# Four feed-forward blocks with convolution and pooling mixers, norms, state outputs

A Trainium2 kernel in raw Bass, and a series of changes to it. Each change is traced through the code, then its result is given.

The kernel runs four feed-forward blocks, a convolution mixer (`mixer_a`) and a pooling mixer (`mixer_c`) over 288 token columns, with RMS norms between them, and it also stores the new convolution and pooling states. The sync engine streams weight chunks into a ring of four `w_raw` slots. The scalar engine makes the high part `w_hi`, GpSimd makes the remainder `w_lo`, and the tensor engine forms each weight product from three matmuls on high and low parts. The vector engine scales, gates, convolves, pools and adds residuals, using PSUM banks and the shared `mix` buffer as scratch. Ordering between engines is by hand-written semaphores, mostly one count per kind of event; vector steps that depend on one another wait on such a count or on `own`, through `mark` and `settle`.

## The inputs

The reference program's inputs, by name, type and shape:

~~~text
x_prompt: float32 [1, 256, 1024]
x_sample: float32 [8, 4, 1024]
state_conv_a: float32 [1, 8, 30, 512]
state_conv_b: float32 [1, 8, 2, 512]
state_pool: float32 [1, 8, 15, 1024]
norm_g: float32 [2, 3, 1024]
ffn_w_in: float32 [2, 2, 1024, 5632]
ffn_w_out: float32 [2, 2, 2816, 1024]
mix_w_in: float32 [1, 1024, 2560]
conv_a_w: float32 [1, 31, 512]
conv_a_b: float32 [1, 512]
ln_a_g: float32 [1, 512]
ln_a_b: float32 [1, 512]
conv_b_w: float32 [1, 3, 512]
mix_w_out: float32 [1, 1024, 1024]
pool_w: float32 [1, 4, 256, 256]
pool_b: float32 [1, 1024]
pool_scale: float32 [1, 1024]
final_norm_g: float32 [1024]
~~~

## The kernel

This version passes the check below.

~~~python
from contextlib import ExitStack
import concourse.bass as bass
from concourse import mybir
F32 = mybir.dt.float32
F32R = mybir.dt.float32r
ALU = mybir.AluOpType
ACT = mybir.ActivationFunctionType
P = 128
PROMPT, SEQS, STEP = 256, 8, 4
T = PROMPT + SEQS * STEP
D = 1024
KD = D // P
DFF = 2816
KF = DFF // P
DA = 512
KA = DA // P
TAPS_A, TAPS_B = 31, 3
HA, HB, HC = TAPS_A - 1, TAPS_B - 1, 15
WINDOWS = (2, 4, 8, 16)
EPS = 1e-6
RING, SLOT = 4, 2048
UNITS = KF // 2
IN_CHUNKS = 2 * UNITS
QUARTERS = 4
Q_SPLIT = ((0, 6), (6, 12), (12, 18), (18, 22))
OUT_CHUNKS = QUARTERS * len(Q_SPLIT)
FFN_CHUNKS = IN_CHUNKS + OUT_CHUNKS
A_UNITS = 10
A_CHUNKS = A_UNITS + 4
FFN_BASE = (0, FFN_CHUNKS + A_CHUNKS, 2 * FFN_CHUNKS + A_CHUNKS, 3 * FFN_CHUNKS + A_CHUNKS + 1)
A_BASE = FFN_CHUNKS
C_BASE = 3 * FFN_CHUNKS + A_CHUNKS
CHUNKS = C_BASE + 1 + FFN_CHUNKS
SPLIT_NORMS = (0, 1, 2, 3, 5)
FFN_NORM = (0, 2, 3, 5)
NEXT_NORM = (1, 3, 4, 6)
SUM_STEPS = KD - 1
SUM_BANK, STAT_BANK, R_BANK = 3, 4, 2
A_OUT_BANK = (3, 0, 1, 2, 4, 5, 6, 7)
LN_BANK = (4, 5, 7, 4)
PC_G, PC_WA, PC_BA, PC_LG, PC_LB, PC_WB, PC_PB, PC_PS = 0, 56, 180, 184, 188, 192, 204, 212
PARAMS = 220
def out_bank(m):
    return 4 + m % 4
def build(nc, a):
    ctx = ExitStack()
    with ctx:
        def sb(name, shape, dt=F32):
            return ctx.enter_context(nc.sbuf_tensor(name, shape, dt))
        def sem(name):
            return ctx.enter_context(nc.semaphore(name))
        w_raw = sb("w_raw", [P, RING, SLOT])
        w_hi = sb("w_hi", [P, RING, SLOT], F32R)
        w_lo = sb("w_lo", [P, RING, SLOT], F32R)
        x = sb("x", [P, KD, T])
        x_hi = sb("x_hi", [P, KD, T], F32R)
        x_lo = sb("x_lo", [P, KD, T], F32R)
        h_hi = sb("h_hi", [P, KF, T], F32R)
        h_lo = sb("h_lo", [P, KF, T], F32R)
        scaled = sb("scaled", [P, 2, T])
        acted = sb("acted", [P, 2, T])
        squares = sb("squares", [P, 2, T])
        rms = sb("rms", [P, T])
        r = sb("r", [P, T])
        square_sum = sb("square_sum", [P, T])
        ones = sb("ones", [P, P])
        eps = sb("eps", [P, 1])
        par = sb("par_sb", [P, PARAMS])
        count_i = sb("count_i", [P, HC], mybir.dt.int32)
        inv_count = sb("inv_count", [P, len(WINDOWS), HC])
        head = sb("head", [P, 2, HC])
        mix = sb("mix", [P, 5760])
        psum = ctx.enter_context(nc.psum_tensor("psum", [P, 8, 512], F32))
        ea_w, eb_w = HA + PROMPT + SEQS * (HA + STEP), HB + PROMPT + SEQS * (HB + STEP)
        ext_a = mix[:, 0:KA * ea_w].rearrange("p (i n) -> p i n", i=KA)
        eb0 = KA * ea_w
        ext_b = mix[:, eb0:eb0 + KA * eb_w].rearrange("p (i n) -> p i n", i=KA)
        y0 = eb0 + KA * eb_w
        y_a = mix[:, y0:y0 + KA * T].rearrange("p (i n) -> p i n", i=KA)
        y_b = mix[:, y0 + KA * T:y0 + 2 * KA * T].rearrange("p (i n) -> p i n", i=KA)
        ln_sq = y_b
        ec_w = HC + PROMPT + SEQS * (HC + STEP)
        ext_c = mix[:, 0:KD * ec_w].rearrange("p (i n) -> p i n", i=KD)
        win = [mix[:, (KD + 2 * z) * ec_w:(KD + 2 * z + 2) * ec_w].rearrange("p (i n) -> p i n", i=2)
               for z in range(2)]
        y_out = mix[:, 0:KD * T].rearrange("p (i n) -> p i n", i=KD)
        def prompt_of(ext, i, hist, at, n=PROMPT):
            return ext[:, i, at:at + n]
        def sample_of(ext, i, hist, at, n=STEP):
            s = ext[:, i, hist + PROMPT:hist + PROMPT + SEQS * (hist + STEP)]
            return s.rearrange("p (s n) -> p s n", s=SEQS)[:, :, at:at + n]
        def bank(b, lo=0, hi=T):
            return psum[:, b, lo:hi]
        def sample_cols(ap):
            return ap.rearrange("p (s n) -> p s n", s=SEQS)
        def pcol(c):
            return par[:, c:c + 1]
        w_landed = [sem(f"w_landed{i}") for i in range(RING)]
        w_high = sem("w_high")
        w_low = sem("w_low")
        w_used = sem("w_used")
        x_landed = sem("x_landed")
        par_landed = sem("par_landed")
        hist_ab_landed = sem("hist_ab_landed")
        hist_c_landed = sem("hist_c_landed")
        consts_set = sem("consts_set")
        pads_set = sem("pads_set")
        count_set = sem("count_set")
        x_new = sem("x_new")
        xg_ready = sem("xg_ready")
        x_high = sem("x_high")
        x_low = sem("x_low")
        squared = sem("squared")
        sum_step = sem("sum_step")
        stat_full = sem("stat_full")
        rms_ready = sem("rms_ready")
        r_ready = sem("r_ready")
        pair_full = sem("pair_full")
        gate_scaled = sem("gate_scaled")
        up_scaled = sem("up_scaled")
        gate_acted = sem("gate_acted")
        hid_ready = sem("hid_ready")
        hid_high = sem("hid_high")
        hid_low = sem("hid_low")
        a_gate_scaled = sem("a_gate_scaled")
        a_gate_acted = sem("a_gate_acted")
        a_evacuated = sem("a_evacuated")
        conv_prompt = sem("conv_prompt")
        conv_sample = sem("conv_sample")
        y_ready = sem("y_ready")
        y_high = sem("y_high")
        y_low = sem("y_low")
        ln_sum_full = sem("ln_sum_full")
        ln_centred = sem("ln_centred")
        ln_squared = sem("ln_squared")
        ln_var_full = sem("ln_var_full")
        ln_std_ready = sem("ln_std_ready")
        ln_scaled = sem("ln_scaled")
        a_out_full = sem("a_out_full")
        a_state_out = sem("a_state_out")
        c_h_ready = sem("c_h_ready")
        pooled_ready = sem("pooled_ready")
        pooled_high = sem("pooled_high")
        pooled_low = sem("pooled_low")
        c_out_full = sem("c_out_full")
        c_state_out = sem("c_state_out")
        y_done = sem("y_done")
        out_stored = sem("out_stored")
        own = sem("own")
        block = ctx.enter_context(nc.Block())
        def x_low_count(n, tiles):
            return KD * SPLIT_NORMS.index(n) + tiles
        def x_new_count(n, tiles):
            return KD * (n - 1) + tiles
        @block.sync
        def _(sp):
            def slot_free(c, more=0):
                sp.wait_ge(w_low, c - RING + 1 + more)
            def load(c, dst0, src0, dst1, src1):
                sp.dma_start(dst0, src0).then_inc(w_landed[c % RING], 16)
                sp.dma_start(dst1, src1).then_inc(w_landed[c % RING], 16)
            def load_in(f, c, half, unit):
                w = a["ffn_w_in"][f // 2, f % 2].rearrange("(k p) (g n) -> p k g n", p=P, g=2)
                dst = w_raw[:, c % RING, :].rearrange("p (k g n) -> p k g n", k=4, g=2)
                k = slice(4 * half, 4 * half + 4)
                cols = bass.ds(unit * 2 * P, 2 * P)
                load(c, dst[:, :, 0, :], w[:, k, 0, cols], dst[:, :, 1, :], w[:, k, 1, cols])
            def load_out(f, c, part, quarter):
                w = a["ffn_w_out"][f // 2, f % 2].rearrange("(k p) n -> p k n", p=P)
                k0, k1 = Q_SPLIT[part]
                km = (k0 + k1) // 2
                dst = w_raw[:, c % RING, 0:(k1 - k0) * 2 * P].rearrange("p (k n) -> p k n", n=2 * P)
                cols = bass.ds(quarter * 2 * P, 2 * P)
                load(c, dst[:, 0:km - k0, :], w[:, k0:km, cols], dst[:, km - k0:k1 - k0, :], w[:, km:k1, cols])
            def ffn(f):
                base = FFN_BASE[f]
                for j in range(RING):
                    if f > 0:
                        slot_free(base + j)
                    load_in(f, base + j, j % 2, j // 2)
                with sp.Fori(0, UNITS // 2 - 1) as i:
                    for j in range(RING, 2 * RING):
                        slot_free(base + j, 4 * i)
                        load_in(f, base + j, j % 2, 2 * i + j // 2)
                for j in range(4 * (UNITS // 2), IN_CHUNKS):
                    slot_free(base + j)
                    load_in(f, base + j, j % 2, j // 2)
                base += IN_CHUNKS
                with sp.Fori(0, QUARTERS) as q:
                    for j in range(RING):
                        slot_free(base + j, 4 * q)
                        load_out(f, base + j, j, q)
            def mixer_a():
                w = a["mix_w_in"][0].rearrange("(k p) n -> p k n", p=P)
                for v in range(A_UNITS):
                    c = A_BASE + v
                    slot_free(c)
                    dst = w_raw[:, c % RING, :].rearrange("p (k g n) -> p k g n", k=KD, g=2)
                    if v < 2 * KA:
                        c0 = (0 if v < KA else 3 * DA) + v % KA * P
                        load(c, dst[:, :, 0, :], w[:, :, c0:c0 + P], dst[:, :, 1, :], w[:, :, c0 + DA:c0 + DA + P])
                    else:
                        c0 = 2 * DA + (v - 2 * KA) * 2 * P
                        dst = w_raw[:, c % RING, :].rearrange("p (k n) -> p k n", k=KD)
                        load(c, dst[:, 0:4, :], w[:, 0:4, c0:c0 + 2 * P], dst[:, 4:8, :], w[:, 4:8, c0:c0 + 2 * P])
                w = a["mix_w_out"][0].rearrange("(k p) n -> p k n", p=P)
                for o in range(4):
                    c = A_BASE + A_UNITS + o
                    slot_free(c)
                    k0, c0 = (KA, 0)[o % 2], o // 2 * 512
                    dst = w_raw[:, c % RING, :].rearrange("p (k n) -> p k n", k=KA)
                    load(c, dst[:, 0:2, :], w[:, k0:k0 + 2, c0:c0 + 512],
                         dst[:, 2:4, :], w[:, k0 + 2:k0 + 4, c0:c0 + 512])
            def mixer_c():
                slot_free(C_BASE)
                w = a["pool_w"][0].rearrange("g (k p) n -> p (g k) n", p=P)
                dst = w_raw[:, C_BASE % RING, :].rearrange("p (k n) -> p k n", k=KD)
                load(C_BASE, dst[:, 0:4, :], w[:, 0:4, :], dst[:, 4:8, :], w[:, 4:8, :])
            ffn(0)
            mixer_a()
            ffn(1)
            ffn(2)
            mixer_c()
            ffn(3)
            for m in range(0, KD, 2):
                sp.wait_ge(y_done, m + 2)
                sp.dma_start(a["y_t"][:, m:m + 2, :], y_out[:, m:m + 2, :]).then_inc(out_stored, 16)
            sp.wait_ge(out_stored, 16 * KD // 2)
        @block.gpsimd
        def _(pool):
            pool.memset(ones[:, :], 1.0)
            pool.memset(eps[:, :], EPS).then_inc(consts_set, 1)
            pool.memset(ext_a[:, :, 0:HA], 0.0)
            pool.memset(ext_b[:, :, 0:HB], 0.0).then_inc(pads_set, 1)
            pool.iota(count_i[:, :], pattern=[[1, HC]], base=1, channel_multiplier=0).then_inc(count_set, 1)
            def low(c, n, more=0):
                pool.wait_ge(w_high, c + 1 + more)
                s = c % RING
                pool.tensor_tensor(w_lo[:, s, 0:n], w_raw[:, s, 0:n], w_hi[:, s, 0:n].bitcast(F32),
                                   ALU.subtract).then_inc(w_low, 1)
            def ffn(f):
                base = FFN_BASE[f]
                with pool.Fori(0, UNITS // 2) as i:
                    for j in range(RING):
                        low(base + j, SLOT, 4 * i)
                for j in range(4 * (UNITS // 2), IN_CHUNKS):
                    low(base + j, SLOT)
                base += IN_CHUNKS
                with pool.Fori(0, QUARTERS) as q:
                    for j in range(RING):
                        low(base + j, (Q_SPLIT[j][1] - Q_SPLIT[j][0]) * 2 * P, 4 * q)
            ffn(0)
            for c in range(A_BASE, A_BASE + A_CHUNKS):
                low(c, SLOT)
            ffn(1)
            ffn(2)
            low(C_BASE, SLOT)
            ffn(3)
        def chunk_cols(c):
            for base in FFN_BASE:
                if base + IN_CHUNKS <= c < base + FFN_CHUNKS:
                    k0, k1 = Q_SPLIT[(c - base - IN_CHUNKS) % 4]
                    return (k1 - k0) * 2 * P
            return SLOT
        @block.scalar
        def _(act):
            def high(c, i=None):
                if c >= CHUNKS:
                    return
                more = 0 if i is None else i
                n = chunk_cols(c)
                act.wait_ge(w_landed[c % RING], 32 * (c // RING + 1) + 32 * more)
                if c >= RING:
                    act.wait_ge(w_used, c - RING + 1 + RING * more)
                act.activation(w_hi[:, c % RING, 0:n], w_raw[:, c % RING, 0:n], ACT.Copy).then_inc(w_high, 1)
            def norm_tile(n, m):
                if n in SPLIT_NORMS:
                    act.wait_ge(xg_ready, x_low_count(n, m + 1))
                    b = A_OUT_BANK[m] if n == 2 else out_bank(m)
                    act.activation(x_hi[:, m, :], bank(b), ACT.Copy).then_inc(x_high, 1)
                if n == 0:
                    act.wait_ge(x_landed, 16)
                else:
                    act.wait_ge(x_new, x_new_count(n, m + 1))
                if m == 0 and n == 2:
                    act.wait_ge(x_low, x_low_count(n, 1))
                if m >= 3:
                    act.wait_ge(sum_step, SUM_STEPS * n + m - 2)
                dst = bank(SUM_BANK) if m == 0 else squares[:, m % 2, :]
                act.activation(dst, x[:, m, :], ACT.Square).then_inc(squared, 1)
            def root(n):
                act.wait_ge(stat_full, n + 1)
                act.activation(rms[:, :], bank(STAT_BANK), ACT.Sqrt, bias=eps[:, :],
                               scale=1.0 / D).then_inc(rms_ready, 1)
            def hidden(f, b, z, j, pairs_before):
                act.wait_ge(gate_scaled, pairs_before + 1)
                act.activation(acted[:, z, :], scaled[:, z, :], ACT.Silu).then_inc(gate_acted, 1)
                act.wait_ge(hid_ready, pairs_before + 1)
                act.activation(h_hi[:, j, :], bank(b), ACT.Copy).then_inc(hid_high, 1)
            def hidden_at(f, p, i=None):
                b = 4 * (p // 2 % 2) + 2 * (p % 2)
                if i is None:
                    hidden(f, b, p % 2, p, KF * f + p)
                else:
                    hidden(f, b, p % 2, bass.ds(4 * i + p, 1), 4 * i + (KF * f + p))
            def ffn(f):
                base = FFN_BASE[f]
                high(base + RING)
                root(FFN_NORM[f])
                high(base + RING + 1)
                hidden_at(f, 0)
                hidden_at(f, 1)
                for p in range(2, 4):
                    high(base + RING + p)
                    hidden_at(f, p)
                with act.Fori(0, 3) as i:
                    for p in range(4, 8):
                        high(base + RING + p, i)
                        hidden_at(f, p, i)
                for p in range(16, IN_CHUNKS):
                    high(base + RING + p)
                    hidden_at(f, p)
                base += IN_CHUNKS
                for q in range(QUARTERS):
                    for j in range(3):
                        high(base + 4 * q + j + RING)
                    for m in (2 * q, 2 * q + 1):
                        norm_tile(NEXT_NORM[f], m)
                    high(base + 4 * q + 3 + RING)
            def split_y(k, b):
                act.activation(h_hi[:, k, :], bank(b), ACT.Copy).then_inc(y_high, 1)
            def mixer_a():
                high(A_BASE + RING)
                root(1)
                for v in range(A_UNITS):
                    if v > 0:
                        high(A_BASE + RING + v)
                    if v < KA:
                        act.wait_ge(a_gate_scaled, v + 1)
                        act.activation(acted[:, v % 2, :], scaled[:, v % 2, :], ACT.Sigmoid).then_inc(a_gate_acted, 1)
                    elif v >= 2 * KA:
                        for t in range(2):
                            i = 2 * (v - 2 * KA) + t
                            act.wait_ge(y_ready, i + 1)
                            split_y(KA + i, 2 * (v % 2) + t)
                for i in range(KA):
                    act.wait_ge(ln_centred, i + 1)
                    act.activation(ln_sq[:, i, :], y_a[:, i, :], ACT.Square).then_inc(ln_squared, 1)
                act.wait_ge(ln_var_full, 1)
                act.activation(rms[:, :], bank(5), ACT.Sqrt, bias=eps[:, :], scale=1.0 / DA).then_inc(ln_std_ready, 1)
                for i in range(KA):
                    act.wait_ge(ln_scaled, i + 1)
                    if i == 3:
                        act.wait_ge(y_low, KA + 1)
                    act.activation(bank(LN_BANK[i]), y_a[:, i, :], ACT.Silu, bias=pcol(PC_LB + i),
                                   scale=pcol(PC_LG + i)).then_inc(y_ready, 1)
                    act.wait_ge(y_ready, KA + i + 1)
                    split_y(i, LN_BANK[i])
                high(A_BASE + A_UNITS + RING)
                high(A_BASE + A_UNITS + 1 + RING)
                for m in range(KA):
                    norm_tile(2, m)
                high(A_BASE + A_UNITS + 2 + RING)
                for m in range(KA, KD - 1):
                    norm_tile(2, m)
                norm_tile(2, KD - 1)
                high(A_BASE + A_UNITS + 3 + RING)
            def mixer_a_state():
                act.wait_ge(a_evacuated, 2 * KA)
                act.wait_ge(hist_ab_landed, 16 * 2 * KA)
                for i in range(KA):
                    act.dma_start(a["new_a_prompt"][:, i, :], ext_a[:, i, PROMPT:PROMPT + HA]).then_inc(a_state_out, 16)
                    act.dma_start(a["new_a_sample"][:, i, :, :], sample_of(ext_a, i, HA, STEP, HA)).then_inc(a_state_out, 16)
                    act.dma_start(a["new_b_prompt"][:, i, :], ext_b[:, i, PROMPT:PROMPT + HB]).then_inc(a_state_out, 16)
                    act.dma_start(a["new_b_sample"][:, i, :, :], sample_of(ext_b, i, HB, STEP, HB)).then_inc(a_state_out, 16)
            def mixer_c_history():
                act.wait_ge(a_state_out, 16 * 4 * KA)
                act.wait_ge(y_low, KD)
                for m in range(KD):
                    act.dma_start(sample_of(ext_c, m, HC, 0, HC), a["hist_c"][:, m, :, :]).then_inc(hist_c_landed, 16)
            def mixer_c():
                root(4)
                for m in range(KD):
                    act.wait_ge(pooled_ready, m + 1)
                    act.activation(h_hi[:, m, :], bank(m % 2), ACT.Copy).then_inc(pooled_high, 1)
                    if m % 2 == 1 and m > 1:
                        norm_tile(5, m - 3)
                        norm_tile(5, m - 2)
                norm_tile(5, KD - 2)
                norm_tile(5, KD - 1)
                high(C_BASE + RING)
            def mixer_c_state():
                act.wait_ge(c_h_ready, KD)
                for m in range(KD):
                    act.dma_start(a["new_c_prompt"][:, m, :], ext_c[:, m, PROMPT:PROMPT + HC]).then_inc(c_state_out, 16)
                    act.dma_start(a["new_c_sample"][:, m, :, :], sample_of(ext_c, m, HC, STEP, HC)).then_inc(c_state_out, 16)
            act.dma_start(x[:, :, :], a["x_t"]).then_inc(x_landed, 16)
            act.dma_start(par[:, :], a["par"]).then_inc(par_landed, 16)
            for i in range(KA):
                act.dma_start(sample_of(ext_a, i, HA, 0, HA), a["hist_a"][:, i, :, :]).then_inc(hist_ab_landed, 16)
                act.dma_start(sample_of(ext_b, i, HB, 0, HB), a["hist_b"][:, i, :, :]).then_inc(hist_ab_landed, 16)
            act.wait_ge(consts_set, 1)
            high(0)
            for m in range(4):
                norm_tile(0, m)
            high(1)
            for m in range(4, KD):
                norm_tile(0, m)
            high(2)
            high(3)
            ffn(0)
            mixer_a()
            mixer_a_state()
            ffn(1)
            mixer_c_history()
            ffn(2)
            mixer_c()
            mixer_c_state()
            ffn(3)
            root(6)
            act.wait_ge(c_state_out, 16 * 2 * KD)
        @block.tensor
        def _(pe):
            def product(b, s, col, hi, lo, k, first, last):
                w_h, w_l = w_hi[:, s, col:col + P], w_lo[:, s, col:col + P]
                pe.matmul(bank(b), w_h, hi[:, k, :], start=first, stop=False)
                pe.matmul(bank(b), w_h, lo[:, k, :], start=False, stop=False)
                return pe.matmul(bank(b), w_l, hi[:, k, :], start=False, stop=last)
            def stat(n):
                pe.wait_ge(sum_step, SUM_STEPS * (n + 1))
                pe.matmul(bank(STAT_BANK), ones[:, :], square_sum[:, :], start=True, stop=True).then_inc(stat_full, 1)
            def unit_half(c, banks, half, more=0, before_last=None):
                pe.wait_ge(w_low, c + 1 + more)
                for z in range(4):
                    g, pair = z % 2, z // 2
                    if z == 3 and before_last is not None:
                        before_last()
                    for k in range(4):
                        mm = product(banks + z, c % RING, (2 * k + g) * 2 * P + pair * P, x_hi, x_lo, 4 * half + k,
                                     half == 0 and k == 0, half == 1 and k == 3)
                    if half == 1 and z == 1:
                        mm.then_inc(pair_full, 1)
                mm.then_inc(w_used, 1)
            def ffn(f):
                base, n = FFN_BASE[f], FFN_NORM[f]
                pe.wait_ge(x_low, x_low_count(n, 4))
                unit_half(base, 0, 0, before_last=lambda: pe.wait_ge(sum_step, SUM_STEPS * (n + 1)))
                pe.wait_ge(x_low, x_low_count(n, KD))
                stat(n)
                unit_half(base + 1, 0, 1)
                pe.wait_ge(r_ready, n + 1)
                unit_half(base + 2, 4, 0)
                unit_half(base + 3, 4, 1)
                with pe.Fori(0, UNITS // 2 - 1) as i:
                    for j in range(4, 8):
                        if j % 2 == 0:
                            pe.wait_ge(hid_low, 4 * i + (KF * f + j - 2))
                        unit_half(base + j, 4 * (j // 2 % 2), j % 2, 4 * i)
                pe.wait_ge(hid_low, KF * f + 2 * (UNITS - 2))
                unit_half(base + IN_CHUNKS - 2, 0, 0)
                unit_half(base + IN_CHUNKS - 1, 0, 1)
                base += IN_CHUNKS
                pe.wait_ge(hid_low, KF * f + 2 * (UNITS - 1))
                nn = NEXT_NORM[f]
                with pe.Fori(0, QUARTERS // 2) as i:
                    for q in range(2):
                        if nn in SPLIT_NORMS:
                            pe.wait_ge(x_low, 4 * i + x_low_count(nn, 2 * q - 2))
                        else:
                            pe.wait_ge(x_new, 4 * i + x_new_count(nn, 2 * q - 2))
                        for part, (k0, k1) in enumerate(Q_SPLIT):
                            c = base + 4 * q + part
                            pe.wait_ge(w_low, 8 * i + c + 1)
                            if q == 0 and part == 3:
                                pe.wait_ge(hid_low, KF * (f + 1))
                            for z in range(2):
                                for k in range(k0, k1):
                                    mm = product(4 + 2 * q + z, c % RING, (k - k0) * 2 * P + z * P, h_hi, h_lo, k,
                                                 k == 0, k == KF - 1)
                            mm.then_inc(w_used, 1)
            def mixer_a():
                for v in range(A_UNITS):
                    c = A_BASE + v
                    banks = 2 * (v % 2)
                    if v == 1:
                        stat(1)
                    if v >= 2:
                        pe.wait_ge(a_evacuated, v - 1)
                    pe.wait_ge(w_low, c + 1)
                    for k in range(KD):
                        if v == 0:
                            pe.wait_ge(x_low, x_low_count(1, k + 1))
                        for z in range(2):
                            mm = product(banks + z, c % RING, (2 * k + z) * P, x_hi, x_lo, k, k == 0, k == KD - 1)
                    mm.then_inc(w_used, 1)
                base = A_BASE + A_UNITS
                pe.wait_ge(y_low, KA)
                def part(c, tiles, k_base, first):
                    pe.wait_ge(w_low, c + 1)
                    for m in tiles:
                        for k in range(KA):
                            mm = product(A_OUT_BANK[m], c % RING, k * 512 + m % 4 * P, h_hi, h_lo, k_base + k,
                                         first and k == 0, not first and k == KA - 1)
                        if not first and m % 4 < 3:
                            mm.then_inc(a_out_full, 1)
                    mm.then_inc(w_used, 1)
                part(base, range(KA), KA, True)
                for i in range(KA):
                    pe.wait_ge(conv_prompt, TAPS_A * (i + 1))
                    pe.wait_ge(conv_sample, TAPS_A * (i + 1))
                    mm = pe.matmul(bank(4), ones[:, :], y_a[:, i, :], start=i == 0, stop=i == KA - 1)
                mm.then_inc(ln_sum_full, 1)
                for i in range(KA):
                    pe.wait_ge(ln_squared, i + 1)
                    mm = pe.matmul(bank(5), ones[:, :], ln_sq[:, i, :], start=i == 0, stop=i == KA - 1)
                mm.then_inc(ln_var_full, 1)
                pe.wait_ge(y_low, KD)
                part(base + 1, range(KA), 0, False)
                part(base + 2, range(KA, KD), KA, True)
                part(base + 3, range(KA, KD), 0, False)
            def mixer_c():
                stat(4)
                pe.wait_ge(w_low, C_BASE + 1)
                for g in range(4):
                    pe.wait_ge(pooled_low, 2 * g + 2)
                    if g >= 2:
                        pe.wait_ge(x_low, x_low_count(5, 2 * g - 2))
                    for z in range(2):
                        for k in range(2):
                            mm = product(out_bank(2 * g + z), C_BASE % RING, (2 * g + k) * 2 * P + z * P, h_hi, h_lo,
                                         2 * g + k, k == 0, k == 1)
                    mm.then_inc(c_out_full if g < 3 else w_used, 1)
            ffn(0)
            mixer_a()
            ffn(1)
            ffn(2)
            mixer_c()
            ffn(3)
            stat(6)
        @block.vector
        def _(dve):
            steps = [0]
            def mark(ins):
                steps[0] += 1
                ins.then_inc(own, 1)
            def settle():
                dve.wait_ge(own, steps[0])
            def xg(n, m):
                b = A_OUT_BANK[m] if n == 2 else out_bank(m)
                if n > 0:
                    dve.wait_ge(x_new, x_new_count(n, m + 1))
                elif m >= 4:
                    dve.wait_ge(x_low, m - 3)
                dve.tensor_scalar(bank(b), x[:, m, :], pcol(PC_G + KD * n + m), None, ALU.mult).then_inc(xg_ready, 1)
            def close_tile(n, m):
                if n in SPLIT_NORMS:
                    b = A_OUT_BANK[m] if n == 2 else out_bank(m)
                    dve.wait_ge(x_high, x_low_count(n, m + 1))
                    dve.tensor_tensor(x_lo[:, m, :], bank(b), x_hi[:, m, :].bitcast(F32), ALU.subtract).then_inc(x_low, 1)
                if m > 0:
                    dve.wait_ge(squared, KD * n + m + 1)
                    if m > 1:
                        dve.wait_ge(sum_step, SUM_STEPS * n + m - 1)
                    dst = square_sum[:, :] if m == KD - 1 else bank(SUM_BANK)
                    dve.tensor_tensor(dst, bank(SUM_BANK), squares[:, m % 2, :], ALU.add).then_inc(sum_step, 1)
            def inverse(n, dst):
                dve.wait_ge(rms_ready, n + 1)
                dve.reciprocal(dst, rms[:, :]).then_inc(r_ready, 1)
                dve.wait_ge(r_ready, n + 1)
            def hidden(f, p, i=0):
                b, z, count = 2 * (p % 4), p % 2, 4 * i + (KF * f + p + 1)
                j = p if isinstance(i, int) else bass.ds(4 * i + p, 1)
                if p % 2 == 0:
                    dve.wait_ge(pair_full, 2 * i + (UNITS * f + p // 2 + 1))
                else:
                    dve.wait_ge(w_used, 4 * i + (FFN_BASE[f] + p + 1))
                dve.tensor_tensor(scaled[:, z, :], bank(b), r[:, :], ALU.mult).then_inc(gate_scaled, 1)
                dve.tensor_tensor(bank(b + 1), bank(b + 1), r[:, :], ALU.mult).then_inc(up_scaled, 1)
                dve.wait_ge(gate_acted, count)
                dve.wait_ge(up_scaled, count)
                dve.tensor_tensor(bank(b), bank(b + 1), acted[:, z, :], ALU.mult).then_inc(hid_ready, 1)
                dve.wait_ge(hid_high, count)
                dve.tensor_tensor(h_lo[:, j, :], bank(b), h_hi[:, j, :].bitcast(F32), ALU.subtract).then_inc(hid_low, 1)
            def ffn(f):
                inverse(FFN_NORM[f], r[:, :])
                with dve.Fori(0, UNITS // 2) as i:
                    for p in range(4):
                        hidden(f, p, i)
                for p in range(4 * (UNITS // 2), KF):
                    hidden(f, p)
                n = NEXT_NORM[f]
                for q in range(QUARTERS):
                    dve.wait_ge(w_used, FFN_BASE[f] + IN_CHUNKS + 4 * (q + 1))
                    for m in (2 * q, 2 * q + 1):
                        dve.scalar_tensor_tensor(out=x[:, m, :], in0=bank(out_bank(m)), scalar=0.5, in1=x[:, m, :],
                                                 op0=ALU.mult, op1=ALU.add).then_inc(x_new, 1)
                        if n in SPLIT_NORMS:
                            xg(n, m)
                    close_tile(n, 2 * q)
                    close_tile(n, 2 * q + 1)
            def glu(v):
                b = 2 * (v % 2)
                dve.wait_ge(w_used, A_BASE + v + 1)
                dve.tensor_tensor(scaled[:, v % 2, :], bank(b + 1), r[:, :], ALU.mult).then_inc(a_gate_scaled, 1)
                mark(dve.tensor_tensor(bank(b), bank(b), r[:, :], ALU.mult))
                dve.wait_ge(a_gate_acted, v + 1)
                settle()
                mark(dve.tensor_tensor(prompt_of(ext_a, v, HA, HA), bank(b, 0, PROMPT), acted[:, v % 2, 0:PROMPT],
                                       ALU.mult))
                dve.tensor_tensor(sample_of(ext_a, v, HA, HA), sample_cols(bank(b, PROMPT, T)),
                                  sample_cols(acted[:, v % 2, PROMPT:T]), ALU.mult).then_inc(a_evacuated, 1)
            def tap_a(i, k):
                n = TAPS_A * i + k
                w = pcol(PC_WA + TAPS_A * i + k)
                for which, src, acc, res in (
                        (conv_prompt, prompt_of(ext_a, i, HA, k), bank(4 + i, 0, PROMPT), y_a[:, i, 0:PROMPT]),
                        (conv_sample, sample_of(ext_a, i, HA, k), sample_cols(bank(4 + i, PROMPT, T)),
                         sample_cols(y_a[:, i, PROMPT:T]))):
                    if k == 0:
                        dve.tensor_scalar(acc, src, w, pcol(PC_BA + i), ALU.mult, ALU.add).then_inc(which, 1)
                    else:
                        dve.wait_ge(which, n)
                        dve.scalar_tensor_tensor(out=res if k == TAPS_A - 1 else acc, in0=src, scalar=w, in1=acc,
                                                 op0=ALU.mult, op1=ALU.add).then_inc(which, 1)
            def conv_b(v):
                i, b = v - KA, 2 * (v % 2)
                dve.wait_ge(w_used, A_BASE + v + 1)
                mark(dve.tensor_tensor(scaled[:, v % 2, :], bank(b), r[:, :], ALU.mult))
                mark(dve.tensor_tensor(bank(b + 1), bank(b + 1), r[:, :], ALU.mult))
                settle()
                mark(dve.tensor_tensor(prompt_of(ext_b, i, HB, HB), bank(b + 1, 0, PROMPT), scaled[:, v % 2, 0:PROMPT],
                                       ALU.mult))
                mark(dve.tensor_tensor(sample_of(ext_b, i, HB, HB), sample_cols(bank(b + 1, PROMPT, T)),
                                       sample_cols(scaled[:, v % 2, PROMPT:T]), ALU.mult))
                last = sample_cols(bank(b + 1, PROMPT, T))
                for k in range(TAPS_B):
                    settle()
                    w = pcol(PC_WB + TAPS_B * i + k)
                    for src, acc, res in (
                            (prompt_of(ext_b, i, HB, k), bank(b + 1, 0, PROMPT), y_b[:, i, 0:PROMPT]),
                            (sample_of(ext_b, i, HB, k), last,
                             sample_cols(y_b[:, i, PROMPT:T]))):
                        if k == 0:
                            ins = dve.tensor_scalar(acc, src, w, None, ALU.mult)
                        else:
                            ins = dve.scalar_tensor_tensor(out=res if k == TAPS_B - 1 else acc, in0=src, scalar=w,
                                                           in1=acc, op0=ALU.mult, op1=ALU.add)
                        if acc is not last or k < TAPS_B - 1:
                            mark(ins)
                ins.then_inc(a_evacuated, 1)
            def gate_b(v):
                dve.wait_ge(a_evacuated, 2 * KA)
                dve.wait_ge(w_used, A_BASE + v + 1)
                for t in range(2):
                    b, i = 2 * (v % 2) + t, 2 * (v - 2 * KA) + t
                    mark(dve.tensor_tensor(bank(b), bank(b), r[:, :], ALU.mult))
                    settle()
                    dve.tensor_tensor(bank(b), bank(b), y_b[:, i, :], ALU.mult).then_inc(y_ready, 1)
                for t in range(2):
                    b, i = 2 * (v % 2) + t, 2 * (v - 2 * KA) + t
                    dve.wait_ge(y_high, i + 1)
                    ins = dve.tensor_tensor(h_lo[:, KA + i, :], bank(b), h_hi[:, KA + i, :].bitcast(F32), ALU.subtract)
                    ins.then_inc(y_low, 1)
            def mixer_a():
                inverse(1, r[:, :])
                dve.wait_ge(pads_set, 1)
                dve.wait_ge(hist_ab_landed, 16 * 2 * KA)
                taps = [(i, k) for i in range(KA) for k in range(TAPS_A)]
                for v in range(A_UNITS):
                    (glu if v < KA else conv_b if v < 2 * KA else gate_b)(v)
                    for _ in range(TAPS_BETWEEN):
                        if taps and taps[0][0] <= v:
                            i, k = taps.pop(0)
                            if k == 0:
                                dve.wait_ge(a_evacuated, i + 1)
                                settle()
                            tap_a(i, k)
                for i, k in taps:
                    if k == 0:
                        dve.wait_ge(a_evacuated, i + 1)
                    tap_a(i, k)
                dve.wait_ge(ln_sum_full, 1)
                for i in range(KA):
                    dve.scalar_tensor_tensor(out=y_a[:, i, :], in0=bank(4), scalar=-1.0 / DA, in1=y_a[:, i, :],
                                             op0=ALU.mult, op1=ALU.add).then_inc(ln_centred, 1)
                dve.wait_ge(ln_std_ready, 1)
                mark(dve.reciprocal(bank(6), rms[:, :]))
                settle()
                for i in range(KA):
                    dve.tensor_tensor(y_a[:, i, :], y_a[:, i, :], bank(6), ALU.mult).then_inc(ln_scaled, 1)
                for i in range(KA):
                    dve.wait_ge(y_high, KA + i + 1)
                    dve.tensor_tensor(h_lo[:, i, :], bank(LN_BANK[i]), h_hi[:, i, :].bitcast(F32),
                                      ALU.subtract).then_inc(y_low, 1)
                def add_out(m):
                    if m % 4 == 3:
                        dve.wait_ge(w_used, A_BASE + A_UNITS + m // 4 * 2 + 2)
                    else:
                        dve.wait_ge(a_out_full, 3 * (m // 4) + m % 4 + 1)
                    dve.tensor_tensor(x[:, m, :], bank(A_OUT_BANK[m]), x[:, m, :], ALU.add).then_inc(x_new, 1)
                    xg(2, m)
                for m in range(KD):
                    add_out(m)
                    if m > 0:
                        close_tile(2, m - 1)
                close_tile(2, KD - 1)
            def mixer_c():
                dve.wait_ge(a_state_out, 16 * 4 * KA)
                mark(dve.memset(ext_c[:, :, 0:HC], 0.0))
                dve.wait_ge(count_set, 1)
                mark(dve.tensor_copy(inv_count[:, 0, :], count_i[:, :]))
                settle()
                for g in (3, 2, 1, 0):
                    mark(dve.tensor_scalar(inv_count[:, g, :], inv_count[:, 0, :], float(WINDOWS[g]), None, ALU.min))
                settle()
                mark(dve.reciprocal(inv_count[:, :, :], inv_count[:, :, :]))
                inverse(4, bank(R_BANK))
                dve.wait_ge(hist_c_landed, 16 * KD)
                for m in range(KD):
                    g = pcol(PC_G + KD * 4 + m)
                    mark(dve.scalar_tensor_tensor(out=prompt_of(ext_c, m, HC, HC), in0=x[:, m, 0:PROMPT], scalar=g,
                                                  in1=bank(R_BANK, 0, PROMPT), op0=ALU.mult, op1=ALU.mult))
                    dve.scalar_tensor_tensor(out=sample_of(ext_c, m, HC, HC), in0=sample_cols(x[:, m, PROMPT:T]),
                                             scalar=g, in1=sample_cols(bank(R_BANK, PROMPT, T)), op0=ALU.mult,
                                             op1=ALU.mult).then_inc(c_h_ready, 1)
                dve.wait_ge(c_h_ready, KD)
                settle()
                def pooled_rest(g):
                    for m in (2 * g, 2 * g + 1):
                        dve.wait_ge(pooled_high, m + 1)
                        dve.tensor_tensor(h_lo[:, m, :], bank(m % 2), h_hi[:, m, :].bitcast(F32),
                                          ALU.subtract).then_inc(pooled_low, 1)
                def residual(g):
                    if g < 3:
                        dve.wait_ge(c_out_full, g + 1)
                    else:
                        dve.wait_ge(w_used, C_BASE + 1)
                    for m in (2 * g, 2 * g + 1):
                        b = bank(out_bank(m))
                        mark(dve.tensor_scalar(b, b, pcol(PC_PB + m), pcol(PC_PS + m), ALU.add, ALU.mult))
                        settle()
                        dve.tensor_tensor(x[:, m, :], b, x[:, m, :], ALU.add).then_inc(x_new, 1)
                        xg(5, m)
                    close_tile(5, 2 * g)
                    close_tile(5, 2 * g + 1)
                for g, w in enumerate(WINDOWS):
                    src, tile, n, z = ext_c, slice(2 * g, 2 * g + 2), 1, 0
                    settle()
                    if g > 0:
                        dve.wait_ge(pooled_ready, 2 * g)
                    while n < w:
                        first = 2 * n - 1
                        mark(dve.tensor_tensor(win[z][:, :, first:ec_w], src[:, tile, first:ec_w],
                                               src[:, tile, first - n:ec_w - n], ALU.add))
                        settle()
                        src, tile, n, z = win[z], slice(0, 2), 2 * n, 1 - z
                    mark(dve.tensor_tensor(head[:, 0, :], src[:, 0, HC:2 * HC], inv_count[:, g, :], ALU.mult))
                    mark(dve.tensor_tensor(head[:, 1, :], src[:, 1, HC:2 * HC], inv_count[:, g, :], ALU.mult))
                    if g > 0:
                        pooled_rest(g - 1)
                        dve.wait_ge(pooled_low, 2 * g)
                    settle()
                    for m in (2 * g, 2 * g + 1):
                        b = m % 2
                        mark(dve.tensor_tensor(bank(b, 0, HC), head[:, b, :], ext_c[:, m, HC:2 * HC], ALU.subtract))
                        mark(dve.scalar_tensor_tensor(out=bank(b, HC, PROMPT), in0=src[:, b, 2 * HC:HC + PROMPT],
                                                      scalar=1.0 / w, in1=ext_c[:, m, 2 * HC:HC + PROMPT],
                                                      op0=ALU.mult, op1=ALU.subtract))
                        dve.scalar_tensor_tensor(out=sample_cols(bank(b, PROMPT, T)), in0=sample_of(src, b, HC, HC),
                                                 scalar=1.0 / w, in1=sample_of(ext_c, m, HC, HC),
                                                 op0=ALU.mult, op1=ALU.subtract).then_inc(pooled_ready, 1)
                    if g > 0:
                        residual(g - 1)
                pooled_rest(3)
                residual(3)
            def final():
                inverse(6, bank(R_BANK))
                dve.wait_ge(c_state_out, 16 * 2 * KD)
                for m in range(KD):
                    dve.scalar_tensor_tensor(out=y_out[:, m, :], in0=x[:, m, :], scalar=pcol(PC_G + KD * 6 + m),
                                             in1=bank(R_BANK), op0=ALU.mult, op1=ALU.mult).then_inc(y_done, 1)
            dve.wait_ge(par_landed, 16)
            dve.wait_ge(x_landed, 16)
            for m in range(4):
                xg(0, m)
            for m in range(4):
                close_tile(0, m)
                xg(0, m + 4)
            for m in range(4, KD):
                close_tile(0, m)
            ffn(0)
            mixer_a()
            ffn(1)
            ffn(2)
            mixer_c()
            ffn(3)
            final()
TAPS_BETWEEN = 9
INPUTS = {
    "x_t": (P, KD, T), "par": (P, PARAMS), "hist_a": (P, KA, SEQS, HA), "hist_b": (P, KA, SEQS, HB),
    "hist_c": (P, KD, SEQS, HC), "ffn_w_in": (2, 2, D, 2 * DFF), "ffn_w_out": (2, 2, DFF, D),
    "mix_w_in": (1, D, 5 * DA), "mix_w_out": (1, D, D), "pool_w": (1, 4, 256, 256),
}
OUTPUTS = {
    "y_t": (P, KD, T), "new_a_prompt": (P, KA, HA), "new_a_sample": (P, KA, SEQS, HA),
    "new_b_prompt": (P, KA, HB), "new_b_sample": (P, KA, SEQS, HB),
    "new_c_prompt": (P, KD, HC), "new_c_sample": (P, KD, SEQS, HC),
}
def kernel(**inputs):
    import numpy as np
    from concourse import bacc
    from concourse.bass_utils import run_bass_kernel_spmd
    g = {k: np.asarray(v) for k, v in inputs.items()}
    def by_partition(v):
        v = v.reshape(*v.shape[:-1], v.shape[-1] // P, P)
        return np.moveaxis(v, -1, 0)
    tokens = np.concatenate([g["x_prompt"].reshape(PROMPT, D), g["x_sample"].reshape(SEQS * STEP, D)])
    par = np.concatenate([
        by_partition(g["norm_g"]).reshape(P, 6 * KD),
        by_partition(g["final_norm_g"]),
        by_partition(g["conv_a_w"][0]).transpose(0, 2, 1).reshape(P, KA * TAPS_A),
        by_partition(g["conv_a_b"][0]), by_partition(g["ln_a_g"][0]), by_partition(g["ln_a_b"][0]),
        by_partition(g["conv_b_w"][0]).transpose(0, 2, 1).reshape(P, KA * TAPS_B),
        by_partition(g["pool_b"][0]), by_partition(g["pool_scale"][0]),
    ], axis=1)
    def history(v):
        return by_partition(v).transpose(0, 3, 1, 2)
    data = {
        "x_t": by_partition(tokens).transpose(0, 2, 1), "par": par,
        "hist_a": history(g["state_conv_a"][0]), "hist_b": history(g["state_conv_b"][0]),
        "hist_c": history(g["state_pool"][0]),
        "ffn_w_in": g["ffn_w_in"], "ffn_w_out": g["ffn_w_out"], "mix_w_in": g["mix_w_in"],
        "mix_w_out": g["mix_w_out"], "pool_w": g["pool_w"],
    }
    data = {k: np.ascontiguousarray(v) for k, v in data.items()}
    nc = bacc.Bacc("TRN2", target_bir_lowering=False, num_devices=1)
    aps = {k: nc.dram_tensor(k, s, F32, kind="ExternalInput").ap() for k, s in INPUTS.items()}
    aps |= {k: nc.dram_tensor(k, s, F32, kind="ExternalOutput").ap() for k, s in OUTPUTS.items()}
    build(nc, aps)
    got = run_bass_kernel_spmd(nc, [data], core_ids=[0]).results[0]
    y = got["y_t"].transpose(2, 1, 0).reshape(T, D)
    def prompt_rows(v):
        return np.ascontiguousarray(v.transpose(2, 1, 0).reshape(1, 1, v.shape[2], -1))
    def sample_rows(v):
        return np.ascontiguousarray(v.transpose(2, 3, 1, 0).reshape(1, SEQS, v.shape[3], -1))
    return (np.ascontiguousarray(y[:PROMPT].reshape(1, PROMPT, D)),
            np.ascontiguousarray(y[PROMPT:].reshape(SEQS, STEP, D)),
            prompt_rows(got["new_a_prompt"]), prompt_rows(got["new_b_prompt"]), prompt_rows(got["new_c_prompt"]),
            sample_rows(got["new_a_sample"]), sample_rows(got["new_b_sample"]), sample_rows(got["new_c_sample"]))
~~~

## The check

Each version is built for the chip and then run in the instruction-level simulator with its race detector on. The run must end, and the outputs must be finite and agree with the reference within bounds. A version can fail by a data race (a PSUM bank conflict among them), a semaphore race, a deadlock, NaN or inf, wrong values, a read of memory that it has not written, or a refusal by the build. The simulator fills memory that was never written with NaN and refuses most reads of bytes that still belong to an earlier tile.

## Change 1, to the kernel above

~~~diff
--- before.py
+++ after.py
@@ -758,7 +758,6 @@
                     mark(dve.tensor_tensor(head[:, 1, :], src[:, 1, HC:2 * HC], inv_count[:, g, :], ALU.mult))
                     if g > 0:
                         pooled_rest(g - 1)
-                        dve.wait_ge(pooled_low, 2 * g)
                     settle()
                     for m in (2 * g, 2 * g + 1):
                         b = m % 2
~~~

The change removes the `pooled_low` wait that followed `pooled_rest(g - 1)` in the vector engine's `mixer_c`, leaving only `settle()` before group `g` is written to `bank(0)` and `bank(1)`. Two things are to be checked: whether the reads of those banks in `pooled_rest(g - 1)` are ordered before the new writes, and whether the tensor engine's reads of `h_lo` remain ordered after its writes.

`pooled_rest(g - 1)` issues two subtractions, each reading `bank(m % 2)` and ending in `.then_inc(pooled_low, 1)`. Neither passes through `mark`, so neither raises `own`. The `settle()` that follows waits only for `own` to reach `steps[0]`, and the last marks in that count are the two `head` multiplies issued before `pooled_rest`. `dve.wait_ge(pooled_high, m + 1)` orders the scalar engine's copy, not this vector read.

For `g` 1, the next instruction, with `m` 2 and `b` 0, writes columns 0 to 14 of `bank(0)`, which the subtraction for `m` 0 reads in full. Where there is no wait on the earlier instruction and no explicit drain, the Trainium skill, page "VectorE: DVE Perf Modes", has an instruction wait for all earlier Vector ones only when it is held by differing start quadrants. Every operand here starts at partition 0. The write is unordered against the read.

On the tensor engine, `pe.wait_ge(pooled_low, 2 * g + 2)` still counts both `h_lo` subtractions of its group, so that read holds. The overwrite of `bank(0)` is the data race.

Verdict: it fails with a data race.

Result: the version failed with a data race.

~~~text
RaceCondition: Single-core race (core 0)
WRITE(psum) without proper synchronization with prior op READ(psum) which is DVE instruction #766, but this WRITE is only synchronized with DVE instructions through #765.
Prior Instruction I-7599 : DVE TensorTensor wait:S[pooled_high]>=1 out=[dt.float32r@h_lo_set:[[6336, 128], [1, 288]]] in=[dt.float32@psum_set:[[4096, 128], [1, 288]], dt.float32@h_hi_set:[[6336, 128], [1, 288]]] op=AluOpType.subtract  update:S[pooled_low]++1
Current Instruction I-7603 : DVE TensorTensor wait:S[own]>=75 out=[dt.float32@psum_set:[[4096, 128], [1, 15]]] in=[dt.float32@head_set:[[30, 128], [1, 15]], dt.float32@mix_set+861:[[5760, 128], [1, 15]]] op=AluOpType.subtract  update:S[own]++1
~~~

## Change 2, to the kernel above

~~~diff
--- before.py
+++ after.py
@@ -174,12 +174,13 @@
                 load(c, dst[:, 0:km - k0, :], w[:, k0:km, cols], dst[:, km - k0:k1 - k0, :], w[:, km:k1, cols])
             def ffn(f):
                 base = FFN_BASE[f]
-                for j in range(RING):
-                    if f > 0:
-                        slot_free(base + j)
-                    load_in(f, base + j, j % 2, j // 2)
-                with sp.Fori(0, UNITS // 2 - 1) as i:
-                    for j in range(RING, 2 * RING):
+                done = 0
+                if f == 0:
+                    for c in range(RING):
+                        load_in(f, c, c % 2, c // 2)
+                    done = 1
+                with sp.Fori(done, UNITS // 2) as i:
+                    for j in range(RING):
                         slot_free(base + j, 4 * i)
                         load_in(f, base + j, j % 2, 2 * i + j // 2)
                 for j in range(4 * (UNITS // 2), IN_CHUNKS):
@@ -313,8 +314,8 @@
                 for p in range(2, 4):
                     high(base + RING + p)
                     hidden_at(f, p)
-                with act.Fori(0, 3) as i:
-                    for p in range(4, 8):
+                with act.Fori(1, 4) as i:
+                    for p in range(4):
                         high(base + RING + p, i)
                         hidden_at(f, p, i)
                 for p in range(16, IN_CHUNKS):
@@ -451,11 +452,11 @@
                 pe.wait_ge(r_ready, n + 1)
                 unit_half(base + 2, 4, 0)
                 unit_half(base + 3, 4, 1)
-                with pe.Fori(0, UNITS // 2 - 1) as i:
-                    for j in range(4, 8):
+                with pe.Fori(1, UNITS // 2) as i:
+                    for j in range(4):
                         if j % 2 == 0:
                             pe.wait_ge(hid_low, 4 * i + (KF * f + j - 2))
-                        unit_half(base + j, 4 * (j // 2 % 2), j % 2, 4 * i)
+                        unit_half(base + j, 2 * (j // 2 * 2), j % 2, 4 * i)
                 pe.wait_ge(hid_low, KF * f + 2 * (UNITS - 2))
                 unit_half(base + IN_CHUNKS - 2, 0, 0)
                 unit_half(base + IN_CHUNKS - 1, 0, 1)
@@ -758,7 +759,6 @@
                     mark(dve.tensor_tensor(head[:, 1, :], src[:, 1, HC:2 * HC], inv_count[:, g, :], ALU.mult))
                     if g > 0:
                         pooled_rest(g - 1)
-                        dve.wait_ge(pooled_low, 2 * g)
                     settle()
                     for m in (2 * g, 2 * g + 1):
                         b = m % 2
~~~

The change renumbers the steady loops of `ffn` on the sync, scalar and tensor engines, and removes the `pooled_low` wait after `pooled_rest(g - 1)` in `mixer_c`. Two things are to be checked: whether every renumbered iteration keeps its chunk, ring slot, bank and semaphore count, and whether `pooled_rest(g - 1)` reads `bank(0)` and `bank(1)` before group `g` overwrites them.

`UNITS // 2` is 5. On the sync engine, trip `i` and index `j` load chunk `base + 4*i + j`, unit `2 * i + j // 2`, after `w_low` reaches `base + j - 3 + 4*i`; for `f == 0`, chunks 0 to 3 precede the loop and `i` starts at 1. The scalar loop covers tiles 4 to 15 with banks 0, 2, 4, 6; `c // RING` is one smaller and `i` one larger, so its sums agree. The tensor loop covers chunks `base + 4` to `base + 19` with banks 0, 0, 4, 4, and its first `hid_low` wait is `KF * f + 2`. Slots depend on `(base + j) % 4`, which `4 * i` leaves alone. The renumbering holds.

In `mixer_c`, the two subtractions of `pooled_rest(g - 1)` read `bank(0)` and `bank(1)` and raise only `pooled_low`. The vector engine no longer waits on that count. `settle()` tests `own`, whose newest marks are the `head` multiplies issued earlier. In group 1 the first subtraction into `bank(b, 0, HC)`, with `b` 0, therefore overwrites `bank(0)` while the read by `pooled_rest(0)` is unordered: a data race.

Verdict: it fails with a data race.

Result: the version failed with a data race.

~~~text
RaceCondition: Single-core race (core 0)
WRITE(psum) without proper synchronization with prior op READ(psum) which is DVE instruction #766, but this WRITE is only synchronized with DVE instructions through #765.
Prior Instruction I-7543 : DVE TensorTensor wait:S[pooled_high]>=1 out=[dt.float32r@h_lo_set:[[6336, 128], [1, 288]]] in=[dt.float32@psum_set:[[4096, 128], [1, 288]], dt.float32@h_hi_set:[[6336, 128], [1, 288]]] op=AluOpType.subtract  update:S[pooled_low]++1
Current Instruction I-7547 : DVE TensorTensor wait:S[own]>=75 out=[dt.float32@psum_set:[[4096, 128], [1, 15]]] in=[dt.float32@head_set:[[30, 128], [1, 15]], dt.float32@mix_set+861:[[5760, 128], [1, 15]]] op=AluOpType.subtract  update:S[own]++1
~~~

## Change 3, to the kernel above

~~~diff
--- before.py
+++ after.py
@@ -313,8 +313,8 @@
                 for p in range(2, 4):
                     high(base + RING + p)
                     hidden_at(f, p)
-                with act.Fori(0, 3) as i:
-                    for p in range(4, 8):
+                with act.Fori(1, 4) as i:
+                    for p in range(4):
                         high(base + RING + p, i)
                         hidden_at(f, p, i)
                 for p in range(16, IN_CHUNKS):
@@ -451,11 +451,11 @@
                 pe.wait_ge(r_ready, n + 1)
                 unit_half(base + 2, 4, 0)
                 unit_half(base + 3, 4, 1)
-                with pe.Fori(0, UNITS // 2 - 1) as i:
-                    for j in range(4, 8):
+                with pe.Fori(1, UNITS // 2) as i:
+                    for j in range(4):
                         if j % 2 == 0:
                             pe.wait_ge(hid_low, 4 * i + (KF * f + j - 2))
-                        unit_half(base + j, 4 * (j // 2 % 2), j % 2, 4 * i)
+                        unit_half(base + j, 2 * (j // 2 * 2), j % 2, 4 * i)
                 pe.wait_ge(hid_low, KF * f + 2 * (UNITS - 2))
                 unit_half(base + IN_CHUNKS - 2, 0, 0)
                 unit_half(base + IN_CHUNKS - 1, 0, 1)
~~~

The change renumbers the steady loops of `ffn` on the scalar and tensor engines, starting `i` at 1 with inner indices from 0, and rewrites the bank expression passed to `unit_half`. Two things are to be checked: whether `high` and `hidden_at` keep their wait counts and `h_hi` tiles, and whether `unit_half` keeps its banks, ring slots and `hid_low` and `w_low` counts.

In the scalar loop `p` is 4 smaller and `i` one larger than before. `high` takes `c = base + RING + p`, so `c // RING` drops by 1 and `32 * more` adds 32 back; `c - RING + 1 + RING * more` loses 4 and gains 4. With `f` 0, the first trip waits for 96 on `w_landed[0]` and 5 on `w_used`: chunk 8 landed, chunk 4 consumed. `chunk_cols` returns `SLOT` for every `c` from `base + 4` to `base + 7`. `hidden_at` forms `4 * i + p`, which runs from 4 to 15, for both the `h_hi` tile and the count, and its banks stay 0, 2, 4, 6. The tail starts at 16.

In the tensor loop, `base + j + 4*i` covers chunks `base + 4` to `base + 19`. `2 * (j // 2 * 2)` gives 0, 0, 4, 4. The `hid_low` wait at `i` 1 is `KF * f + 2` for `j` 0, releasing banks 0 to 3, and `KF * f + 4` for `j` 2, releasing banks 4 to 7. `w_low` is awaited at `base + j + 1 + 4*i`, the chunk's own count, and `c % RING` ignores multiples of 4. Every index and count is kept.

Verdict: it passes the check.

Result: the version passed the check.

## Change 4, on top of change 3

~~~diff
--- before.py
+++ after.py
@@ -174,12 +174,13 @@
                 load(c, dst[:, 0:km - k0, :], w[:, k0:km, cols], dst[:, km - k0:k1 - k0, :], w[:, km:k1, cols])
             def ffn(f):
                 base = FFN_BASE[f]
-                for j in range(RING):
-                    if f > 0:
-                        slot_free(base + j)
-                    load_in(f, base + j, j % 2, j // 2)
-                with sp.Fori(0, UNITS // 2 - 1) as i:
-                    for j in range(RING, 2 * RING):
+                done = 0
+                if f == 0:
+                    for c in range(RING):
+                        load_in(f, c, c % 2, c // 2)
+                    done = 1
+                with sp.Fori(done, UNITS // 2) as i:
+                    for j in range(RING):
                         slot_free(base + j, 4 * i)
                         load_in(f, base + j, j % 2, 2 * i + j // 2)
                 for j in range(4 * (UNITS // 2), IN_CHUNKS):
~~~

The change folds the sync engine's first four `ffn` loads into its `Fori` loop, except for `f == 0`, where they stay outside and the loop starts at 1. Two things are to be checked: whether each `slot_free` wait names the count that releases the slot being loaded, and whether every chunk is loaded once, with its own weight unit and `w_landed` semaphore.

Chunk `c = base + 4*i + j` goes into slot `c % RING`, last occupied by chunk `c - 4`. The last reader of that `w_raw` slot is `low`, which waits for `w_high` and then raises `w_low` once per chunk, in chunk order. `slot_free(base + j, 4 * i)` waits for `base + j - 3 + 4*i`, which is `c - 3`, the count after chunk `c - 4`. With `f` 1, `i` 0 and `j` 0 that is 49 for chunk 52, so chunk 48 is finished. With `f` 0 the loop starts at `i` 1 and waits for 1 before chunk 4; chunks 0 to 3 need no wait because their slots are unused.

For `f` 0, the preamble loads chunks 0 to 3 and four trips load 4 to 19. For other `f`, five trips load offsets 0 to 19. The unchanged tail loads 20 and 21. Half `j % 2` and unit `2 * i + j // 2` are the remainder and quotient of `4*i + j` by 2. `w_landed` is chosen by `(base + j) % RING`, the chunk's own slot, and gains 32 per chunk, matching `32 * (c // RING + 1)` in `high`. Each chunk is loaded once, into a released slot.

Verdict: it passes the check.

Result: the version passed the check.

## Change 5, to the kernel above

~~~diff
--- before.py
+++ after.py
@@ -549,8 +549,6 @@
                 b = A_OUT_BANK[m] if n == 2 else out_bank(m)
                 if n > 0:
                     dve.wait_ge(x_new, x_new_count(n, m + 1))
-                elif m >= 4:
-                    dve.wait_ge(x_low, m - 3)
                 dve.tensor_scalar(bank(b), x[:, m, :], pcol(PC_G + KD * n + m), None, ALU.mult).then_inc(xg_ready, 1)
             def close_tile(n, m):
                 if n in SPLIT_NORMS:
~~~

The change removes from `xg` the `x_low` wait that preceded the writes of tiles 4 to 7 in norm 0. Two things are to be checked: whether the scalar engine's copy into `x_hi` has read `bank(out_bank(m))` before the bank is rewritten, and whether the `x_lo` subtraction in `close_tile` is ordered before the `tensor_scalar` that rewrites the bank it reads.

`out_bank(m)` is `4 + m % 4`, so tile `m + 4` reuses the bank of tile `m`. The scalar engine copies that bank into `x_hi` and raises `x_high`. `close_tile(0, m)` holds the vector queue at `dve.wait_ge(x_high, x_low_count(n, m + 1))`, which is `m + 1` for norm 0, and `xg(0, m + 4)` is issued after it. The scalar read of each bank is finished before the rewrite, so the first place holds.

After that wait, `close_tile(0, 0)` issues the `x_lo` subtraction, which reads `bank(4)` and raises `x_low`. Because `m` is 0, the branch `if m > 0` adds neither a wait nor an instruction. The next vector instruction is `xg(0, 4)`, whose `tensor_scalar` writes all of `bank(4)`. With `n` 0 it has no wait in front of it now, and the earlier `x_high` wait covers only work that came before the subtraction. By the held rule on the Trainium skill page "VectorE: DVE Perf Modes", operands that all start at partition 0 hold nothing back. The rewrite of `bank(4)` races with the subtraction still reading it.

Verdict: it fails with a data race.

Result: the version failed with a data race.

~~~text
RaceCondition: Single-core race (core 0)
WRITE(psum) without proper synchronization with prior op READ(psum) which is DVE instruction #5, but this WRITE is only synchronized with DVE instructions through #1.
Prior Instruction I-6304 : DVE TensorTensor wait:S[x_high]>=1 out=[dt.float32r@x_lo_set:[[2304, 128], [1, 288]]] in=[dt.float32@psum_set+2048:[[4096, 128], [1, 288]], dt.float32@x_hi_set:[[2304, 128], [1, 288]]] op=AluOpType.subtract  update:S[x_low]++1
[cut]
~~~

## Change 6, on top of change 4

~~~diff
--- before.py
+++ after.py
@@ -314,8 +314,8 @@
                 for p in range(2, 4):
                     high(base + RING + p)
                     hidden_at(f, p)
-                with act.Fori(1, 4) as i:
-                    for p in range(4):
+                with act.Fori(0, 3) as i:
+                    for p in range(4, 8):
                         high(base + RING + p, i)
                         hidden_at(f, p, i)
                 for p in range(16, IN_CHUNKS):
@@ -452,11 +452,11 @@
                 pe.wait_ge(r_ready, n + 1)
                 unit_half(base + 2, 4, 0)
                 unit_half(base + 3, 4, 1)
-                with pe.Fori(1, UNITS // 2) as i:
-                    for j in range(4):
+                with pe.Fori(0, UNITS // 2 - 1) as i:
+                    for j in range(4, 8):
                         if j % 2 == 0:
                             pe.wait_ge(hid_low, 4 * i + (KF * f + j - 2))
-                        unit_half(base + j, 2 * (j // 2 * 2), j % 2, 4 * i)
+                        unit_half(base + j, 4 * (j // 2 % 2), j % 2, 4 * i)
                 pe.wait_ge(hid_low, KF * f + 2 * (UNITS - 2))
                 unit_half(base + IN_CHUNKS - 2, 0, 0)
                 unit_half(base + IN_CHUNKS - 1, 0, 1)
~~~

The change returns the steady `ffn` loops of the scalar and tensor engines to inner indices 4 to 7 with `i` from 0, while the sync engine keeps its folded load loop. Two things are to be checked: whether the sync engine's loads and `slot_free` counts match the chunks `high` expects, and whether the restored loops keep the right banks and `hid_low` counts.

The sync engine's trip loads chunk `base + 4*i + j` into slot `(base + j) % 4`, with `i` from 1 for `f` 0 and from 0 otherwise, after `w_low` reaches `base + j - 3 + 4*i`, the count for the slot's previous chunk. Each load adds 32 to that slot's `w_landed`. The scalar loop, `i` 0 to 2 and `p` 4 to 7, splits chunks `base + 8` to `base + 19` and waits for `32 * (c // RING + 1) + 32 * more`. For `base` 90, `p` 4 and `i` 0, `c` is 98 and the wait is 800. Slot 2 has then received chunks 2, 6, up to 98, which is 25 loads of 32. The loads meet the counts.

`hidden_at` with `p` 4 to 7 uses banks 0, 2, 4, 6 and tiles `4 * i + p` from 4 to 15; the vector engine's `2 * (p % 4)` names the same banks. The tensor loop runs four trips with `j` 4 to 7. `4 * (j // 2 % 2)` gives 0, 0, 4, 4, and the first `hid_low` waits are `KF * f + 2` and `KF * f + 4`, the counts of the tiles that last used those bank halves. The last trip ends at chunk `base + 19`, after which the tail takes over.

Verdict: it passes the check.

Result: the version passed the check.
